# A change to a kernel

A Trainium2 kernel in raw Bass. Each change is traced through the code before it is run; then its result is given, and at the end why.

## The inputs

From the reference program:

~~~python
D_MODEL = 1024
BATCH = 1
SEQ = 512
DEPTH = 2
N_A_LAYERS = DEPTH // 2
N_B_LAYERS = DEPTH - N_A_LAYERS
Q_BLOCK = 128
NEG_INF = -1e30
NORM_EPS = 1e-6
NSA_HEADS = 16
NSA_GROUPS = 4
NSA_HPG = NSA_HEADS // NSA_GROUPS
NSA_DH = 64
CMP_BLOCK = 32
CMP_STRIDE = 16
CMP_HIDDEN = 256
SLC_BLOCK = 64
SLC_TOP = 16
WINDOW = 512
FORCE_SCORE = 1e4
NSA_IN_WIDTH = NSA_HEADS * NSA_DH + 6 * NSA_GROUPS * NSA_DH + 3 * NSA_HEADS
MLA_HEADS = 8
QK_NOPE = 128
QK_ROPE = 64
MLA_V = 128
Q_LORA = 384
KV_LORA = 256
ROPE_THETA = 10000.0
FFN_HIDDEN = -(-8 * D_MODEL // (3 * 256)) * 256
_gather_bg = jax.vmap(jax.vmap(lambda src, idx: src[idx]))
N_MIXERS = 2
N_GDN_LAYERS = (DEPTH + N_MIXERS - 1) // N_MIXERS
N_GLA_LAYERS = DEPTH // N_MIXERS
CHUNK = 64
CONV_K = 4
GDN_HEADS = 8
GDN_DK = 128
GDN_DV = 256
GDN_KEY = GDN_HEADS * GDN_DK
GDN_VAL = GDN_HEADS * GDN_DV
GDN_QKV = 2 * GDN_KEY + GDN_VAL
GDN_IN = GDN_QKV + GDN_VAL + 2 * GDN_HEADS
GLA_HEADS = 4
GLA_DK = 128
GLA_DV = 256
def setup_inputs(seed=0):
    out = dict(first_inputs(seed))
    for name, value in second_inputs(seed + 1).items():
        if name != "x":
            out[name + "_2"] = value
    return out
def setup_inputs(seed=0):
    import zlib
    import numpy as np
    out = dict(_drawn_inputs(seed))
    spreads = {}
    factors = {'a_attn_norm': 3.999,
     'a_q_norm': 8.0,
     'a_kcmp_norm': 8.0,
     'a_kslc_norm': 8.0,
     'a_kwin_norm': 8.0,
     'a_cmp_pos_k': 8.0,
     'a_cmp_pos_v': 5.612,
     'a_cmp_k_b1': 8.0,
     'a_cmp_v_b1': 8.0,
     'kv_norm': 8.0,
     'kv_c_norm': 8.0,
     'kv_k_norm': 8.0,
     'b_attn_norm': 8.0,
     'b_q_a_norm': 8.0,
     'b_q_norm': 8.0,
     'gdn_norm_w_2': 8.0,
     'gla_b_gk_2': 6.682,
     'gla_norm_w_2': 8.0}
    for name, (base, spread) in spreads.items():
        noise = np.random.default_rng([zlib.crc32(name.encode()), seed]).standard_normal(out[name].shape)
        drawn = base * np.exp(spread * noise) if base else spread * noise
        out[name] = jnp.asarray(drawn.astype(out[name].dtype))
    for name, factor in factors.items():
        out[name] = (out[name] * factor).astype(out[name].dtype)
    return out
~~~

## The kernel

This version passes the check below. Parts that the changes do not touch are left out, as marked.

~~~python
from contextlib import ExitStack
import numpy as np
import concourse.bass as bass
from concourse import mybir
P = 128
F32, F32R = mybir.dt.float32, mybir.dt.float32r
ALU = mybir.AluOpType
ACT = mybir.ActivationFunctionType
AX_X = mybir.AxisListType.X
T = 512
D = 1024
TT = T // P
DC = D // P
BIG = 3e32
HEADS, GROUPS, DH = 16, 4, 64
# ... lines 16 to 71 left out
def build_in(nc, io, ctx):
# ... lines 73 to 175 left out
    NPAIR = HEADS // 2
# ... lines 177 to 179 left out
    qT = take(NPAIR, T)
# ... lines 181 to 214 left out
    blocks = [flat2(pcT[:, :, :]).rearrange("p (c n) -> p c n", c=CMPC), flat2(qT[:, NPAIR // 2:, :]).rearrange("p (c n) -> p c n", c=CMPC)]
    bias_first = [var[:, :], bias_pair0]
    bias_later = [[plain[:, 6 + odd, :] for plain in (hT, h_raw)] for odd in range(2)]
    STEP_PIECES = [[(0, 0), (2, 0)], [(3, 0)], [(1, 0), (1, 1)], [(3, 1)], [(0, 1), (2, 1)]]
    PAIR_STEPS = len(STEP_PIECES)
    STEPS = NPAIR * PAIR_STEPS
    POOL_STEPS = 6
# ... lines 222 to 246 left out
        before = [u for u in range(w) if TURNS[u][2] == TURNS[w][2]]
# ... lines 248 to 283 left out
    def pair_step(v):
        pair, rest = divmod(v, PAIR_STEPS)
# ... lines 286 to 293 left out
    for two in range(2, STEPS, 2):
        SHARED += [(SCORE, v) for v in (two + 2, two + 3) if v < STEPS] + [(TURN, two), (TURN, two + 1)]
# ... lines 296 to 307 left out
    def ops_before(v):
        return sum(2 * len(STEP_PIECES[u % PAIR_STEPS]) for u in range(v))
# ... lines 310 to 347 left out
    def pe_nsa(pe):
# ... lines 349 to 514 left out
        def turn(v):
# ... lines 516 to 519 left out
            for ab in range(2):
                if v < POOL_STEPS:
                    pe.wait_ge(S("n_weighted_pool"), 2 * v + ab + 1)
                elif ab == 0:
                    pe.wait_ge(S("n_weighted"), v - POOL_STEPS + 1)
                else:
                    pe.wait_ge(S("n_weighted_pool"), POOL_STEPS + v + 1)
# ... lines 527 to 529 left out
        def values(v):
            pair, pieces = pair_step(v)
            bank = 6 + pair % 2
            if v % PAIR_STEPS == 0:
# ... lines 534 to 567 left out
        for v in range(2, STEPS, 2):
            if v + 2 < STEPS:
# ... lines 570 to 581 left out
        values(STEPS - 1)
# ... lines 583 to 590 left out
        for q in range(4):
# ... lines 592 to 594 left out
            if q == 0:
                pe.wait_ge(S("n_o_split"), NPAIR - 1)
                for n in range(2):
                    out(n, range(DC - 1))
                pe.wait_ge(S("n_o_split"), NPAIR)
# ... lines 600 to 608 left out
    def act_nsa(act):
# ... lines 610 to 754 left out
        def upper_o(pair):
            act.wait_ge(S("n_valued"), (pair + 1) * PAIR_STEPS)
# ... lines 757 to 764 left out
        for v in range(STEPS):
            if v == 1:
                exps(3)
            if 2 <= v < STEPS - 2:
# ... lines 769 to 774 left out
            if v % PAIR_STEPS == 1 and v > 1:
                upper_o(v // PAIR_STEPS - 1)
# ... lines 777 to 782 left out
        upper_o(NPAIR - 1)
        nsa_passed(act_panels)
    def dve_nsa(dve, link):
# ... lines 786 to 875 left out
        def head_bias(pair, ab):
            slope = float(np.float32(2.0 ** (-8.0 * (2 * pair + ab + 1) / HEADS)))
            nc.vector.tensor_scalar(bias_of(pair)[ab], alibi, slope, None, ALU.mult).then_inc(S("n_head_bias"), 1)
# ... lines 879 to 928 left out
        nc.vector.tensor_scalar(kcmp_st, ps[:, 4, PIECE:PIECE + P], kc_sum, None, ALU.mult).then_inc(S("n_kcmp_vector"), 1)
        await_turned(dve, "kcmp")
        by_group = lambda out: out[:, :, :].rearrange("p (g a) d -> p g a d", a=2)
        for half in range(2):
            last = nc.vector.tensor_scalar(by_group(kbd)[:, :, half, :], ps[:, turn_bank("kcmp"), 0:P].rearrange("p (g j) -> p g j", g=GROUPS),
                                           V("kcmp_norm"), mask_k[:, half:half + 1], ALU.mult, ALU.mult)
        last.then_inc(S("n_read_d"), 1)
        dve.wait_ge(S("n_kcmp_product"), 2)
        for half in range(2):
            last = nc.vector.tensor_scalar(by_group(vbd)[:, :, half, :], ps[:, 5, PIECE:PIECE + KV_COLS].rearrange("p (g d) -> p g d", g=GROUPS),
                                           mask_v[:, half:half + 1], None, ALU.mult)
        last.then_inc(S("n_kcmp_vector"), 1)
        cmp_bias(0)
        normed(N_Q[1])
        inverse(N_Q[1])
        stage_queries(N_Q[1], 0)
        stage_queries(N_Q[1], 1)
        cmp_weights(0)
        save_queries(N_Q[1], 0)
        save_queries(N_Q[1], 1)
        head_bias(0, 0)
        head_bias(0, 1)
        cmp_bias(1)
        normed(N_Q[2])
        inverse(N_Q[2])
        stage_queries(N_Q[2], 0)
        stage_queries(N_Q[2], 1)
        cmp_weights(1)
        save_queries(N_Q[2], 0)
        save_queries(N_Q[2], 1)
        def biased(v):
            pair, pieces = pair_step(v)
            if v % PAIR_STEPS == 0:
                dve.wait_ge(S("n_head_bias"), 2 * pair + 2)
            if v == 2:
                dve.wait_ge(S("n_reduced"), 2 * len(N_NORMED))
            if v >= NB:
                dve.wait_ge(S("n_turned"), v - NB + 1)
            wait_apart(dve, "n_scores", v + 1)
            k = 0
            for t, br, at, n in pieces:
                for ab in range(2):
                    nc.vector.tensor_tensor_reduce(out=prob[v % NB][:, ab, at:at + n], in0=ps[:, BANKS_OF[SCORE, v] + ab, at:at + n], in1=bias_of(pair)[ab][:, T - n:T],
                                                   scale=1.0, scalar=3e38, op0=ALU.add, op1=ALU.min,
                                                   accum_out=pmin[v % NB][:, k:k + 1]).then_inc(S("n_biased"), 1)
                    k += 1
        def inverse_sums(v):
            dve.wait_ge(S("n_exp"), ops_before(v + 1))
            sums = psum[v % NB][:, 0:2 * len(pair_step(v)[1])]
            nc.vector.reciprocal(sums, sums).then_inc(S("n_inv"), 1)
        def weighted(v):
            pair, pieces = pair_step(v)
            b = v % NB
            inverse_sums(v)
            dve.wait_ge(S("n_inv"), v + 1)
            for k, (t, br, at, n) in enumerate(pieces):
                gate = 2 * pair * 3 + 1 + br
                last = nc.vector.tensor_scalar(prob[b][:, 0, at:at + n], prob[b][:, 0, at:at + n], psum[b][:, 2 * k:2 * k + 1], gates[:, t, gate:gate + 1],
                                               ALU.mult, ALU.mult)
            last.then_inc(S("n_weighted"), 1)
        def lower_out(n):
            slot, i = nsa_slot(N_OUT + n // 4)
            dve.wait_ge(S("n_upper"), uppers.index(N_OUT) + n + 1)
            rows = slice(n % 4 * 4, n % 4 * 4 + 4)
            low(lo_ring[slot][:, rows, :], ring[slot][:, rows, :], hi_ring[slot][:, rows, :]).then_inc(split[slot] if n % 4 == 3 else S("out_lower"), 1)
        def lower_o(pair):
            dve.wait_ge(S("n_o_upper"), pair + 1)
            low(h_lo[:, pair, :], ps[:, 6 + pair % 2, :], h_hi[:, pair, :]).then_inc(S("n_o_split"), 1)
        biased(0)
        biased(1)
        reduce(N_Q[3], 0)
        inverse_sums(0)
        reduce(N_Q[3], 1)
        variance(N_Q[3])
        inverse_sums(1)
        inverse(N_Q[3])
        stage_queries(N_Q[3], 0)
        stage_queries(N_Q[3], 1)
        biased(2)
        cmp_bias(2)
# ... lines 1009 to 1020 stand in the diff
                cmp_weights(2)
            if v == 3:
                cmp_bias(3)
            if v == 4:
                cmp_weights(3)
            if v % PAIR_STEPS in (1, 2) and v // PAIR_STEPS + 1 < NPAIR:
                head_bias(v // PAIR_STEPS + 1, v % PAIR_STEPS - 1)
            if v in OUT_PIECE_AT:
                lower_out(OUT_PIECE_AT.index(v))
        lower_o(NPAIR - 1)
        def out_ready(n):
            if n % 2:
                dve.wait_ge(used[nsa_slot(N_OUT + n // 2)[0]], nsa_slot(N_OUT + n // 2)[1] + 2)
            else:
                dve.wait_ge(S("n_out"), n // 2 + 1)
        nsa_passed(dve_panels)
        dve_ffn_start(dve, link, "ffn0", "ffn_norm0", out_ready)
    uppers = [N_VC, N_KSL, N_KW, N_VSL, N_VW, N_Q0, N_Q[1], N_Q[2], N_Q[3]] + [N_OUT + q for q in range(4)]
    def pool_nsa(pool):
        def lower(p):
            slot, i = nsa_slot(p)
            wait_apart(pool, "n_upper", uppers.index(p) + 1)
            low(lo_ring[slot][:, :, :], ring[slot][:, :, :], hi_ring[slot][:, :, :], nc.gpsimd).then_inc(split[slot], 1)
        for p in (N_KW, N_VSL, N_VW, N_Q0):
            lower(p)
        for p in N_Q[2:]:
            lower(p)
        def weighted(v, ab):
            pair, pieces = pair_step(v)
            b = v % NB
            for k, (t, br, at, n) in enumerate(pieces):
                gate = (2 * pair + ab) * 3 + 1 + br
                last = nc.gpsimd.tensor_scalar(prob[b][:, ab, at:at + n], prob[b][:, ab, at:at + n], psum[b][:, 2 * k + ab:2 * k + ab + 1],
                                               gates[:, t, gate:gate + 1], ALU.mult, ALU.mult)
            last.then_inc(S("n_weighted_pool"), 1)
        for v in range(STEPS):
            pool.wait_ge(S("n_inv"), v + 1)
            if v < POOL_STEPS:
                weighted(v, 0)
            weighted(v, 1)
    fresh(AFTER_SPLIT)
    KQ, HT = DC // 2, T // 2
    BLOCK_COLS = KQ * P
    X11, X21, X22, U1, T2, T3, T4 = range(7)
    def wide(pair):
        return [flat2(part[:, :, :]) for part in pair]
    def piece(pair, n):
        return [part[:, n * KQ * HT:(n + 1) * KQ * HT].rearrange("p (k t) -> p k t", k=KQ) for part in pair]
    def tiles(plain):
        return [plain[:, n * T:(n + 1) * T] for n in range(plain.shape[1] // T)]
    upper_half, lower_half = wide((hT, h_hi)), wide((h_raw, h_lo))
    late_x = [wide(take(DC, T, parts=True)) for _ in range(2)]
    ahead6 = take(6 * KQ * HT, parts=True)
    fresh(AFTER_SPLIT)
    all14 = take(14 * KQ * HT, parts=True)
    six = take(6, T)
    ffn_silu = [take(T) for _ in range(2)]
    late_sums = take(4, BLOCK_COLS, parts=True)
    ffn_u2, ffn_y, ffn_p5, ffn_c22 = [take(HT) for _ in range(4)]
    first_hi = take(T, parts=True)[1]
    ffn_x = {"ffn0": (late_x[0][1], late_x[1][1]), "ffn1": (upper_half[1], lower_half[1])}
    ffn_x = {f: [part.rearrange("p (k t) -> p k t", k=DC) for part in parts] for f, parts in ffn_x.items()}
    ffn_act = {"ffn0": tiles(late_x[0][0]) + tiles(late_x[1][0]), "ffn1": tiles(upper_half[0]) + tiles(lower_half[0])}
    ffn_act = {f: [six[:, n, :] for n in range(6)] + later for f, later in ffn_act.items()}
    low_of = {"ffn0": {X11: (ahead6, 0), U1: (ahead6, 1), X21: (ahead6, 2), X22: (ahead6, 3), T2: (upper_half, 0), T3: (upper_half, 1), T4: (upper_half, 2)},
              "ffn1": {X11: (all14, 8), U1: (all14, 9), X21: (all14, 10), X22: (all14, 11), T2: (all14, 0), T3: (all14, 1), T4: (all14, 2)}}
    high_of = {"ffn0": {X11: (ahead6, 4), X21: (ahead6, 5), X22: (lower_half, 0), U1: (lower_half, 1), T2: (lower_half, 2), T3: (lower_half, 3), T4: (upper_half, 3)},
               "ffn1": {X11: (all14, 12), X21: (all14, 13), X22: (all14, 3), U1: (all14, 4), T2: (all14, 5), T3: (all14, 6), T4: (all14, 7)}}
    x_plain = {f: [piece(*low_of[f][x])[0] for x in range(7)] for f in low_of}
    x_low = {f: [piece(*low_of[f][x])[1] for x in range(7)] for f in low_of}
    x_high = {f: [piece(*high_of[f][x])[1] for x in range(7)] for f in high_of}
    x_by_halves = {"ffn0": (ahead6[0], 0), "ffn1": (all14[0], 8)}
    def act_parts(f, n):
        hi, lo = [flat2(part[f][(X11, X21)[n // 2]]) for part in (x_high, x_low)]
        cols = slice(n % 2 * T, (n % 2 + 1) * T)
        return hi[:, cols], lo[:, cols]
    def first_parts(f):
        return first_hi, late_sums[1][:, 0, :]
    ffn_total, ffn_square = six[:, 1, :], [six[:, 2 + n, :] for n in range(2)]
    FFN_DOWN = FC // 2
    PLAIN_PANELS = 3
    SUMS_SLOT = 1
    GU_SLOTS = {"ffn0": (3, 0, 2), "ffn1": (0, 2, 3)}
    DOWN_SLOTS = {"ffn0": (0, 2, 3, 1), "ffn1": (2, 3, 0, 1)}
    GU_BANKS = [(0, 1), (2, 3), (4, 5)]
    Y_BANK, SUM_BANK = 6, 7
    def gu_slot(f, b):
        return GU_SLOTS[f][b % 3]
    def gu_count(f, slot):
        return sum(gu_slot(f, b) == slot for b in range(FC))
# ... lines 1111 to 1997 left out
    def dve_mla(dve, link, lower):
# ... lines 1999 to 2129 left out
        def biased(v):
            pair, t, n = m_step(v)
            wait_apart(dve, "m_scores", v + 1)
            if v >= 3:
                wait_apart(dve, "m_prob_turned", v - 2)
            for ab in range(2):
                last = nc.vector.tensor_tensor_reduce(out=mprob[v % 3][:, ab, 0:n], in0=ps[:, 2 * (v % 2) + ab, 0:n], in1=causal[:, T - n:T], scale=1.0, scalar=3e38,
                                                      op0=ALU.add, op1=ALU.min, accum_out=mmin[v % 3][:, ab:ab + 1])
            link(last)
            nc.vector.tensor_tensor(mbias[v % 3], mmin[v % 3], q_inv[:, t, 2 * pair:2 * pair + 2], ALU.mult).then_inc(S("m_biased"), 1)
        def weighted(v):
            pair, t, n = m_step(v)
            dve.wait_ge(S("m_exp"), v + 1)
            link(nc.vector.reciprocal(msum[v % 3], msum[v % 3]))
            for ab in range(2):
                last = nc.vector.tensor_scalar(mprob[v % 3][:, ab, 0:n], mprob[v % 3][:, ab, 0:n], msum[v % 3][:, ab:ab + 1], None, ALU.mult)
            last.then_inc(S("m_weighted"), 1)
# ... lines 2147 to 2159 left out
        biased(0)
        save(5 * TT + 2)
        biased(1)
        query_scale(1)
        save(5 * TT + 3)
        for v in range(M_STEPS):
            weighted(v)
            if v + 2 < M_STEPS:
                biased(v + 2)
# ... lines 2169 to 3820 left out
    before = p[:, None] <= p[None, :]
# ... lines 3822 to 3921 left out
~~~

## The check

Each version is built for the chip and then run in the instruction-level simulator with its race detector on. The run must end, and the outputs must be finite and agree with the reference within bounds. A version can fail by a data race, a semaphore race, a deadlock, NaN or inf, wrong values, a read of memory that it has not written, or a refusal by the build. The simulator fills memory that was never written with NaN and refuses most reads of bytes that still belong to an earlier tile. The race detector takes semaphore waits and drains, with what follows from them, as order. Queue order serves between TensorE's matmuls and transposes, except in the row-tile case below; on another engine it does not order a compute instruction's write after an earlier compute instruction's read, whatever the distance. It also counts as data races, when nothing orders them, two engines on one PSUM bank and 32-partition quadrant, reads included; two matmuls from different row tiles of one tiling mode into one bank and quadrant; and two Pool instructions in which different Q7 cores both read or both write the same 16 partitions, the cores being counted from each operand's start partition. A wait on an engine's compute instruction covers its earlier compute instructions. Most reads of SBUF or PSUM bytes last written under another tensor's name are refused, padding included.

## Change 1, to the kernel above

~~~diff
--- before.py
+++ after.py
@@ -1009,12 +1009,17 @@
         save_queries(N_Q[3], 0)
         save_queries(N_Q[3], 1)
         for v in range(1, STEPS):
-            if v >= POOL_STEPS:
-                weighted(v)
-            if v + 2 < STEPS:
-                biased(v + 2)
-            if v + 1 < min(POOL_STEPS, STEPS):
-                inverse_sums(v + 1)
+            if v == 1:
+                biased(3)
+            elif v % 2 == 0:
+                for u in (v, v + 1):
+                    if u >= POOL_STEPS:
+                        weighted(u)
+                    else:
+                        inverse_sums(u)
+                for u in (v + 2, v + 3):
+                    if u < STEPS:
+                        biased(u)
             if v % PAIR_STEPS == 2 and v > 2:
                 lower_o(v // PAIR_STEPS - 1)
             if v == 1:
~~~

### Trace

1. The diff has one hunk, inside the main loop of `dve_nsa`. It removes the per-step sequence `weighted(v)` (for v ≥ 6), `biased(v + 2)`, `inverse_sums(v + 1)` (for v + 1 < 6). It adds `biased(3)` at v = 1, and at even v it runs `weighted(u)` or `inverse_sums(u)` for u = v, v+1, then `biased(v + 2)` and `biased(v + 3)`. It touches `prob`, `pmin` and `psum` slots `% NB`, score banks `BANKS_OF[SCORE, v]`, `bias_of(pair)`, and the semaphores `n_biased`, `n_inv`, `n_weighted`, `n_head_bias`, `n_turned`, `n_scores` and `n_exp`. It adds no new operand, engine or space.

2. Constants: NPAIR = 16 // 2 = 8, PAIR_STEPS = 5, STEPS = 40, POOL_STEPS = 6.

3. Coverage and counts.
- Old: biased 0, 1, 2 before the loop, then 3..39. inverse_sums 0, 1 before the loop, then 2..5, then 6..39 inside `weighted`.
- New biased: 3 at v=1; 4, 5 at v=2; and so on to 38, 39 at v=36; none at v=38.
- New inverse and weighted: inverse 2, 3 at v=2; inverse 4, 5 at v=4; weighted 6, 7 at v=6; up to weighted 38, 39 at v=38.
- Every index runs once and in ascending order, so `n_biased`, `n_inv` and `n_weighted` count as before. Only positions move: odd-indexed work comes one trip earlier, and inverse 2 and 4 come one trip later.

4. Can `biased(u)` wait on a head bias that the same engine has not yet issued? It has `if v % PAIR_STEPS == 0: dve.wait_ge(S("n_head_bias"), 2 * pair + 2)`. The only printed increment is in `head_bias`, which is `nc.vector.tensor_scalar(...).then_inc(S("n_head_bias"), 1)`. That is a VectorE instruction on the same queue as the wait. Lines left out might hold another increment; the count below tests whether one is needed.

5. When `head_bias` is issued. `head_bias(0, 0)` and `head_bias(0, 1)` before the loop bring the count to 2. In the loop, `if v % PAIR_STEPS in (1, 2) and v // PAIR_STEPS + 1 < NPAIR` runs at the end of the trip, after the changed block:
- v=1 gives 3, and v=2 gives 4.
- v=6 gives 5, and v=7 gives 6.
- v=11 gives 7, and v=12 gives 8.
- The pattern ends at v=32 with 16.

The total of 16 equals the last wait, 2·7 + 2 = 16, so these increments account for all of the waits.

6. Old placement: biased(5p) ran at trip v = 5p − 2 and needed 2p + 2. The second head bias for pair p was issued at trip 5(p−1) + 2 = 5p − 3, one trip earlier. The margin was exactly one trip.

7. New placement, taken by hand for each pair start u:
- u=5 is odd, so it is the `v + 3` of trip v=2. It needs `n_head_bias` ≥ 2·1 + 2 = 4. At that point VectorE has issued head_bias(0,0), (0,1) and (1,0) from trip v=1, a count of 3. head_bias(1,1) comes later in trip v=2, after the changed block.
- u=10 is the `v + 2` of trip v=8 and needs 6. The count reached 6 at v=7, so this wait is met.
- u=15 runs at v=12 and needs 8, while the count is 7. u=25 runs at v=22 and u=35 at v=32, with the same shortfall.

The first of these is decisive. The Trainium skill, in "PSUM — Partial Sum Buffer", states that the ScalarE, VectorE and GpSimdE queues are strict FIFO. The increment that would bring the count to 4 sits behind the wait for 4 in that queue, so VectorE can never pass `biased(5)`.

8. Does something else fail before that wait is reached? The new order up to that point is biased(3) and the rest of trip 1, then inverse_sums(2), inverse_sums(3), biased(4), and the wait in biased(5). The old order was biased(3), inverse(2), rest of trip 1, biased(4), inverse(3), rest of trip 2. The rest of trip 1 includes `cmp_weights(2)` or whatever the `if v == 1:` context governs, and `head_bias(1, 0)`.

9. inverse_sums(2) now follows the rest of trip 1. It keeps `dve.wait_ge(S("n_exp"), ops_before(3))`, where ops_before(3) = 4 + 2 + 4 = 10. Pool consumes it through `pool.wait_ge(S("n_inv"), 3)`, so the read of `psum[2 % NB]` stays ordered. A stall would arise if the rest of trip 1 needed TensorE work queued behind turn(2), which waits for `n_weighted_pool` ≥ 5 and 6 and so for inverse(2). Those TensorE lines are left out. Such a stall would also be a hang, only an earlier one.

10. inverse_sums(3) now precedes biased(4). It waits for `n_exp` ≥ ops_before(4) = 12. ScalarE issues `exps(3)` at its v == 1, which needs biased(3), already issued. exps(4) comes later on ScalarE in the printed loop, so no cycle through biased(4) shows. The reciprocal works in place on `psum[3 % NB]` after the wait for the exps that write it, which orders the access.

11. biased(4) moves later relative to inverse(3) and keeps its waits: `wait_apart(dve, "n_scores", 5)` for the PSUM read and `n_turned` ≥ 4 − NB + 1 for slot reuse when 4 ≥ NB. An instruction that moves later with the same waits loses no order behind the work that those waits cover. The value of NB is left out.

12. The rest of trip 1 lost the `n_exp` ≥ 10 wait that used to precede it. `head_bias(1, 0)` writes `bias_of(1)[0]`. The body of `bias_of` is left out. The printed `bias_later` places later biases in `hT` or `h_raw` rows 6 and 7, and the trips before do not read those rows as biases. A race is possible if the removed wait was what ordered this write after an earlier reader of those rows, but no printed line shows such a reader tied to `n_exp`. The preceding biased(3) still waits for `n_scores` ≥ 4, which covers earlier TensorE work.

13. Later trips, briefly. biased(v + 3) now precedes the `lower_o` and `head_bias` calls of trip v, and weighted(v + 1) comes before biased(v + 2). These orders matter only from v=6 onward, and the run does not get that far.

14. Weighing. The wait for `n_head_bias` ≥ 4 in biased(5) at trip v=2 stands ahead of the instruction that supplies the fourth increment, on the same queue. It blocks on every schedule. TensorE, ScalarE and Pool should then stall on `n_biased`, `n_inv` and `n_weighted`. The race of step 12 is only possible and rests on no printed line, so it ranks below. The run is expected to hang with `n_head_bias` at 3.

Verdict before the run: it deadlocks (chance of passing: 2 in 100).

### Result

The version deadlocked.

~~~text
DeadlockException: Deadlock detected!
simulate(): machine quiescent with 57 timeline(s) still parked — deadlock:
  core 0 I-103: parked on SemWait { wait: SyncWait { sync_type: semaphore, id: 107, ant_name: Some("panel3_used"), wait_mode: sem_ge_imm, wait_value: Some(5), wait_reg: None }, receive_overhead_ns: 0 }
  core 0 I-2685: parked on SemWait { wait: SyncWait { sync_type: semaphore, id: 223, ant_name: Some("n_head_bias"), wait_mode: sem_ge_imm, wait_value: Some(4), wait_reg: None }, receive_overhead_ns: 11 }
  core 0 I-572: parked on SemWait { wait: SyncWait { sync_type: semaphore, id: 157, ant_name: Some("n_biased"), wait_mode: sem_ge_imm, wait_value: Some(17), wait_reg: None }, receive_overhead_ns: 8 }
  core 0 I-5778: parked on SemWait { wait: SyncWait { sync_type: semaphore, id: 226, ant_name: Some("n_inv"), wait_mode: sem_ge_imm, wait_value: Some(5), wait_reg: None }, receive_overhead_ns: 35 }
[cut]
~~~

## Trying a fix

Step 7 found it: `I-2685` is parked on `n_head_bias` ≥ 4 for `biased(5)`; `n_biased` ≥ 17 is one past the sixteen of `biased(0)` to `biased(4)`. Both biases of a pair must precede the block's `biased` calls at u = 5, 15, 25 and 35.

~~~diff
--- before.py
+++ after.py
@@ -1018,4 +1018,8 @@
                     else:
                         inverse_sums(u)
+            if v % PAIR_STEPS == 2 and v // PAIR_STEPS + 1 < NPAIR:
+                for ab in range(2):
+                    head_bias(v // PAIR_STEPS + 1, ab)
+            if v % 2 == 0:
                 for u in (v + 2, v + 3):
                     if u < STEPS:
@@ -1029,6 +1033,4 @@
             if v == 4:
                 cmp_weights(3)
-            if v % PAIR_STEPS in (1, 2) and v // PAIR_STEPS + 1 < NPAIR:
-                head_bias(v // PAIR_STEPS + 1, v % PAIR_STEPS - 1)
             if v in OUT_PIECE_AT:
                 lower_out(OUT_PIECE_AT.index(v))
~~~

Both biases of pair p + 1 are issued at trip 5p + 2, ahead of `biased(5p + 5)` at trip 5p + 2 or 5p + 3, and the total stays 16. The preceding `n_exp` waits cover the earlier readers of a bias buffer that alternates by pair, as `bias_later` suggests. At v = 2 they also restore the wait of step 12. The remaining risk is a slot, bank or ordering fault in the later paired trips that the deadlock hid. Chance of passing: 73 in 100.

The patched version passed the check.

The run confirms that the `n_head_bias` waits are met and that no race or second stall shows in the later trips; the patched version was not run on a chip. The patch cures the fault and keeps the paired order. It gives up having one head bias per trip: both now stand in one trip, at even v just ahead of the paired `biased` calls. That the bias buffer alternates by pair was a guess at the left-out body of `bias_of`.

## Why change 1 failed

A wait on a semaphore that only the waiting engine's own instructions raise must stand behind enough of them in its queue. That follows from the code, together with the Trainium skill, "PSUM — Partial Sum Buffer", which states that the VectorE queue is strict FIFO. Before the change, `biased(v + 2)` put the first `biased` of each pair after pair 0 one trip after that pair's second `head_bias`. A chip would hang too (not run), since the wait cannot be met on any schedule.

The trace in hindsight. Step 7 decided it and holds. Three steps hold a false sentence, and none changed the verdict. Step 3 says that odd-indexed work comes one trip earlier: this holds for biased(5) and weighted(7) onward, but biased(3) stays in trip 1, and inverse_sums(3) and inverse_sums(5) stay in trips 2 and 4. Step 13 says that its orders matter only from v=6 onward: biased(v + 3) ahead of the `head_bias` call of trip v already matters at v=2. Step 14 names `n_weighted` among the expected stalls: the printed `turn(v)` waits for it only from v=6, and TensorE cannot pass `turn(4)`, which waits for `n_weighted_pool` ≥ 9 while Pool is parked on `n_inv` ≥ 5. The shortfalls that step 7 listed at v=12, 22 and 32 were not reached, and the patched version removes them.

Steps 9, 11 and 12 rested on left-out lines: the TensorE order, `NB` and `bias_of`. The result settles step 9, since VectorE got as far as biased(5) without an earlier stall. The race that step 12 called possible did not show. The deadlocked run reported none, and the patched version moves `head_bias(1, 0)` to v=2, behind the `n_exp` ≥ 12 wait of inverse_sums(3), so its pass says nothing of the earlier placement at v=1.

To carry over. When a change issues work earlier in a loop, take each wait in the moved work whose semaphore the same engine increments, and count the increments issued ahead of it on that queue at the trips where the awaited value rises. A margin of one trip is used up by a lookahead that grows by one.
